# A change to a kernel

A Trainium2 kernel in Tile for eight cores. Each change is traced through the code before it is run; then its result is given, and at the end why.

## The inputs

From the reference program:

~~~python
D_MODEL = 1024
BATCH = 1
SEQ = 512
DEPTH = 2
N_META = 16
EPS = 1e-6
A_HEADS = 4
A_WIDTH = D_MODEL
A_HEAD_DIM = A_WIDTH // A_HEADS
A_CHUNK = 64
B_WIDTH = D_MODEL
B_BLOCKS = 8
B_BLOCK_DIM = B_WIDTH // B_BLOCKS
B_CONV = 4
LRU_C = 8.0
C_HEADS = D_MODEL // 128
C_QK_DIM = D_MODEL // (2 * C_HEADS)
C_V_DIM = 2 * C_QK_DIM
ROT_DIM = C_QK_DIM // 4
ROPE_THETA = 500000.0
Q_BLOCK = 128
D_FF = 4 * D_MODEL
N_AB = (DEPTH + 1) // 2
N_C = DEPTH // 2
AB_SPLITS = [A_WIDTH, A_WIDTH, A_WIDTH, A_WIDTH, A_HEADS, A_HEADS, B_WIDTH, B_WIDTH]
AB_IN = sum(AB_SPLITS)
C_SPLITS = [C_HEADS * 2 * C_QK_DIM, C_HEADS * 2 * C_QK_DIM, C_HEADS * C_V_DIM]
C_IN = sum(C_SPLITS)
kernel_name = "hybrid_mlstm_rglru_diffattn_trunk"
~~~

The reference program's inputs, by name, type and shape, before any split over the cores:

~~~text
x: bfloat16 [1, 512, 1024]
meta_tokens: bfloat16 [16, 1024]
norm_mix: bfloat16 [2, 1024]
norm_mlp: bfloat16 [2, 1024]
norm_final: bfloat16 [1024]
ab_w_in: bfloat16 [1, 1024, 6152]
ab_if_bias: bfloat16 [1, 8]
mlstm_norm: bfloat16 [1, 1024]
lru_conv_w: bfloat16 [1, 4, 1024]
lru_conv_b: bfloat16 [1, 1024]
lru_w_r: bfloat16 [1, 8, 128, 128]
lru_b_r: bfloat16 [1, 1024]
lru_w_i: bfloat16 [1, 8, 128, 128]
lru_b_i: bfloat16 [1, 1024]
lru_lambda: bfloat16 [1, 1024]
ab_w_out: bfloat16 [1, 2048, 1024]
c_w_in: bfloat16 [1, 1024, 3072]
c_lambda: bfloat16 [1, 4, 64]
c_subln: bfloat16 [1, 128]
c_w_out: bfloat16 [1, 1024, 1024]
mlp_w1: bfloat16 [2, 1024, 4096]
mlp_w2: bfloat16 [2, 4096, 1024]
~~~

## The kernel

This version passes the check below. Parts that the changes do not touch are left out, as marked.

~~~python
import contextlib
import math
import ml_dtypes
import numpy as np
import concourse.bass as bass
from concourse import mybir
G8 = [list(range(8))]
BF = mybir.dt.bfloat16
F32 = mybir.dt.float32
ACT = mybir.ActivationFunctionType
ALU = mybir.AluOpType
AX = mybir.AxisListType
T = 528
NM = 16
HT = 264
QW = 272
HS = (256, 272)
CS = (256, 128, 144)
CO = (0, 256, 384)
SEQ = 512
D = 1024
KT = 8
EPS = 1e-6
LAM_INIT = 0.8 - 0.6 * math.exp(-0.3 * 1)
NEG = -1e30
# ... lines 26 to 44 left out
def _tables():
# ... lines 46 to 58 left out
    ang = np.arange(T, dtype=np.float32)[None, :] * inv[:, None]
    cos = np.ones((128, T), np.float32)
    sin = np.zeros((128, T), np.float32)
    rot = np.zeros((128, 128), np.float32)
# ... lines 63 to 78 left out
def kernel(tc, ins, outs):
# ... lines 80 to 82 left out
    V, S, PE, GP, SP = nc.vector, nc.scalar, nc.tensor, nc.gpsimd, nc.sync
# ... lines 84 to 86 left out
    with contextlib.ExitStack() as stk:
        wp = stk.enter_context(tc.sbuf_pool(name="w", bufs=1))
        hp_ = stk.enter_context(tc.sbuf_pool(name="h", bufs=1))
        mix = contextlib.ExitStack()
        ap = mix.enter_context(tc.sbuf_pool(name="a0", bufs=1))
        rp = mix.enter_context(tc.sbuf_pool(name="r0", bufs=2))
        def W(shape, name, dt=BF):
            return wp.tile(shape, dt, name=name)
        def A(shape, name, dt=F32, tag=None):
            return ap.tile(shape, dt, name=name, tag=tag or name)
        def Hh(n, name, tag=None):
            return [hp_.tile([128, m], F32, name=f"{name}{p}", tag=f"{tag or name}{p}") for p, m in enumerate(n)]
        S.preload_act_table_set("natural_log_exp_and_others")
        x = ins["x"]
        win = ins["ab_w_in"]
        def load_cols(name, off, n, src=win):
            t = W([128, KT, n], name)
            SP.dma_start(out=t[:], in_=src[0, :, bass.ds(off, n)].rearrange("(k p) c -> p k c", p=128))
            return t
# ... lines 106 to 115 left out
        S.dma_start(out=grow[:], in_=ins["norm_mix"][0, :].rearrange("(k p) -> k p", p=128))
# ... lines 117 to 150 left out
        SP.dma_start(out=xs[0:16, 4, :], in_=x[0, 496:512, bass.ds(pid * 128, 128)])
        w1, w2 = [], []
        def load_mlp(l):
            a = W([128, KT, 512], f"w1_{l}")
# ... lines 155 to 162 left out
            SP.dma_start(out=b[:, 2:4, :], in_=ins["mlp_w2"][l, 256:512, :].rearrange("(k p) c -> p k c", p=128))
            w1.append(a)
            w2.append(b)
        load_mlp(0)
# ... lines 167 to 180 left out
        SP.dma_start(out=wco[:], in_=ins["c_w_out"][0].rearrange("(k p) c -> p k c", p=128))
        ones = W([128, 128], "ones")
        V.memset(ones[:], 1.0)
        ones8 = W([8, 128], "ones8", F32)
        V.memset(ones8[:], 1.0 / D)
# ... lines 186 to 191 left out
        def mm(ps, pairs):
            n = len(pairs)
            for i, (l, r) in enumerate(pairs):
                PE.matmul(ps, lhsT=l, rhs=r, start=(i == 0), stop=(i == n - 1))
        def rpow(o, i, e=-0.5):
            S.activation(o, i, ACT.Ln, bias=epsc[0:o.shape[0], :])
            S.activation(o, o, ACT.Exp, scale=e)
        def rsq(o, i):
            S.activation(o, i, ACT.Abs_reciprocal_sqrt, bias=epsc[0:o.shape[0], :])
        mps = contextlib.ExitStack()
        psum = mps.enter_context(tc.psum_pool(name="ps0", bufs=4))
        def P2():
            return psum.tile([128, 2, 512], F32, name="ps")
        def both(w_):
            ps = P2()
            for p in range(2):
                mm(ps[:, p, 0:HT], [(w_(k), hnT[:, k, HT * p:HT * p + HT]) for k in range(KT)])
            return ps
        def own(w_):
            ps = P2()
            for c in range(2):
                mm(ps[:, c, 0:QW], [(w_[:, k, 128 * c:128 * c + 128], hnq[:, k, :]) for k in range(KT)])
            return ps
        def h2v(t):
            return t.rearrange("p (a b) -> p a b", a=2)
        c0 = math.sqrt(2.0 / math.pi)
        KN = [128, 128, 128, 128, 16]
        ET = mybir.EngineType
# ... lines 220 to 225 left out
        def warm0(n):
            for _ in range(n):
                PE.matmul(wps[:, 0, :], lhsT=ones[:], rhs=wsrc[:], start=True, stop=True)
        gT = A([128, KT, 1], "gT", BF)
        hnT = A([128, KT, T], "hnT", BF)
# ... lines 231 to 234 left out
        pp = psum.tile([128, 2, 1024], BF, name="ps")
# ... lines 236 to 240 left out
        def rows(i):
            n = KN[i]
            junk = rp.tile([128, D], BF, name="junk")
            sts[i] = rp.tile([128, 2], F32, name="st", bufs=5)
            if i == 2:
                V.scalar_tensor_tensor(out=junk[0:n, :], in0=xr[i][0:n, :], scalar=1.0 / D, in1=xr[i][0:n, :], op0=ALU.mult, op1=ALU.mult,
                                       accum_out=sts[i][0:n, 0:1])
            else:
                S.activation(junk[0:n, :], xr[i][0:n, :], ACT.Square, scale=1.0 / 32, accum_out=sts[i][0:n, 0:1])
            rpow(sts[i][0:n, 1:2], sts[i][0:n, 0:1])
        def turn_rows(i):
            n = KN[i]
            hr = rp.tile([128, D], BF, name="hr")
            V.tensor_scalar_mul(hr[0:n, :], xr[i][0:n, :], sts[i][0:n, 1:2])
            tps[i] = psum.tile([128, KT, 256], BF, name="ps")
            for k in range(KT):
                PE.transpose(tps[i][:, k, 0:n], hr[0:n, 128 * k:128 * k + 128], ident[0:n, 0:n])
        def put_rows(i):
            n = KN[i]
            m = 4 if i == 3 else KT
            V.tensor_mul(hnT[:, 0:m, 128 * i:128 * i + n], tps[i][:, 0:m, 0:n], gT[:, 0:m].to_broadcast([128, m, n]))
            for k in range(m, KT):
                S.activation(hnT[:, k, 128 * i:128 * i + n], tps[i][:, k, 0:n], ACT.Copy, scale=gTf[:, k:k + 1])
# ... lines 264 to 282 left out
        def gates(p):
            mm(gps[:, p, 0:HT], [(wgr[:, k, :, :].rearrange("p a b -> p (a b)"), hnT[:, k, HT * p:HT * p + HT]) for k in range(KT)])
# ... lines 285 to 290 left out
        pp = psum.tile([128, 2, 1024], BF, name="ps")
# ... lines 292 to 297 left out
        F = A([128, T], "F")
        Gt = A([128, T], "Gt")
        M = A([128, T], "M")
# ... lines 301 to 329 left out
        S.copy(h2v(gx[:]), gtp[:, :, 0:HT])
        S.preload_act_table_set("exp_and_others")
        cps = P2()
        for p in range(2):
# ... lines 334 to 348 left out
        for ps, w_ in ((rps, wr), (ips, wi)):
            for p in range(2):
                PE.matmul(ps[:, p, 0:HT], lhsT=w_[:], rhs=xcb[:, HT * p:HT * p + HT], start=True, stop=True)
        Ti = A([128, T], "Ti")
        Tr = A([128, T], "Tr")
# ... lines 354 to 364 left out
        S.activation(gg[:], gg[:], ACT.Tanh)
        S.preload_act_table_set("natural_log_exp_and_others")
        kps = [both(lambda k, c=c: wk[:, k, 128 * c:128 * c + 128]) for c in range(2)]
        gcol = A([128, 5], "gcol")
        ar = A([128, 5, QW], "ar")
        em = A([128, QW], "em")
        def decay(i):
            n = KN[i]
            V.scalar_tensor_tensor(out=ar[0:n, i, :], in0=nmq[0:n, :], scalar=gcol[0:n, i:i + 1], in1=cap[0:n, i, :], op0=ALU.add, op1=ALU.min)
        for i in range(5):
            n = KN[i]
            jk = rp.tile([128, 128], F32, name="jk")
# ... lines 377 to 398 left out
        with tc.collective(replica_groups=G8, shared_outs=[ya_all[0][:], ya_all[1][:], yb_all[:]], sems=3) as cc:
# ... lines 400 to 410 left out
            def inner(j):
                ps = P2()
                m = 2 if j < 2 else 1
                for i in range(2 * j, 2 * j + m):
                    n = KN[i]
                    mm(ps[0:n, i - 2 * j, 0:QW], [(kT[:, c, 128 * i:128 * i + n], qT[:, c, :]) for c in range(2)])
                n = KN[2 * j]
                sl = slice(2 * j, 2 * j + m)
                V.scalar_tensor_tensor(out=sd[0:n, sl, :], in0=ps[0:n, 0:m, 0:QW], scalar=1.0 / 16,
                                       in1=Dm[0:n, sl, :], op0=ALU.mult, op1=ALU.mult)
            def vals(i0, i1):
                ps = P2()
                n = KN[i0]
                ps_v = ps[:].rearrange("p a (b v) -> p (a b) v", b=2)
                for i in range(i0, i1):
                    mm(ps_v[0:n, i - i0, :], [(hnT[:, k, 128 * i:128 * i + n], wv[:, k, :]) for k in range(KT)])
                S.copy(vv[0:n, i0:i1, :], ps_v[0:n, 0:i1 - i0, :])
# ... lines 428 to 437 left out
            vlt = psum.tile([128, 2 * D], BF, name="ps")
# ... lines 439 to 442 left out
            num = [P2(), P2()]
            mm(den[:, 0, 0:QW], [(ones[0:KN[i], :], sd[0:KN[i], i, :]) for i in range(5)])
            for c in range(2):
                mm(num[c][:, 0, 0:QW], [(vv[0:KN[i], i, 128 * c:128 * c + 128], sd[0:KN[i], i, :]) for i in range(5)])
# ... lines 447 to 458 left out
            ps = P2()
            mm(ps[:, 0, 0:QW], [(ident[:], rin2[:])] + [(ones[:], sqa[:, c, :]) for c in range(2)])
            ra = A([128, QW], "ra")
            S.activation(ra[:], ps[:, 0, 0:QW], ACT.Ln)
# ... lines 463 to 470 left out
        lv4 = lvb[:].rearrange("p (a b) -> p a b", a=4)
        V.tensor_mul(lp[:, 0, :], lv4[:, 0, :], lv4[:, 1, :])
        V.tensor_mul(lp[:, 1, :], lv4[:, 2, :], lv4[:, 3, :])
        ls = W([128, 2], "ls", F32)
        V.tensor_reduce(out=ls[:], in_=lp[:], axis=AX.X, op=ALU.add)
        le = W([128, 2], "le", F32)
        S.activation(le[:], ls[:], ACT.Exp)
        S.preload_act_table_set("abs_reciprocal_sqrt_and_small")
        nlam = W([128, 1], "nlam", F32)
        V.tensor_sub(nlam[:], le[:, 1:2], le[:, 0:1])
        V.tensor_scalar_add(nlam[:], nlam[:], -LAM_INIT)
        l0.close()
        mps.close()
        mix.close()
        ap = stk.enter_context(tc.sbuf_pool(name="a1", bufs=1, reuse_waits="tile"))
        rp = stk.enter_context(tc.sbuf_pool(name="r1", bufs=2, reuse_waits="tile"))
        stk.enter_context(tc.manual_schedule(engines={ET.PE, ET.Activation, ET.DVE}))
        L1 = (256, 256)
        def pair(lead, name, ns, dt=BF):
            return [A(lead + [n], f"{name}{p}", dt) for p, n in enumerate(ns)]
        def gathered(name, ns):
            return pair([128, 8], name + "_all", ns), pair([8], name + "_ss", ns, F32)
        psx = contextlib.ExitStack()
        psum = psx.enter_context(tc.psum_pool(name="ps1", bufs=7, reuse_waits="tile"))
        wbank = psum.tile([128, 512], F32, name="wb", bufs=1)
        def bank(dt=F32):
            return psum.tile([128, 512 if dt == F32 else 1024], dt, name="ps")
        def warm(n):
            for _ in range(n):
                PE.matmul(wbank[:, 0:512], lhsT=ident[:], rhs=w1[0][:, 0, :], start=True, stop=True)
        def bcast(dst, src, pat, **kw):
            sem = sems.pop()
            inc = cc.remote_dma_broadcast_einops(dst[:], src[:], remote_sem=sem, **{kw.get("how", "repeat"): pat})
            cc.wait_inc(sem, inc, acquire=[dst[:]])
        class Norm:
            def __init__(self, name, ns, bufs):
                self.ns, self.all, self.ss, self.sq = ns, bufs[0], bufs[1], {}
                self.hg, self.row = pair([128], name + "_hg", ns), pair([1], name + "_row", ns, F32)
            def send(self, p, h, gcol):
                V.tensor_scalar_mul(self.hg[p][:], h, gcol)
                bcast(self.all[p], self.hg[p], "R p f -> S p R f")
            def squares(self, p, h):
                self.sq[p] = rp.tile([128, QW], BF, name="sq")
                S.activation(self.sq[p][:, 0:self.ns[p]], h, ACT.Square)
            def send_ss(self, p, vec=True):
                n = self.ns[p]
                ps = bank()
                PE.matmul(ps[0:1, 0:n], lhsT=ones[:, 0:1], rhs=self.sq[p][:, 0:n], start=True, stop=True)
                V.tensor_copy(self.row[p][:], ps[0:1, 0:n]) if vec else S.copy(self.row[p][:], ps[0:1, 0:n])
                bcast(self.ss[p], self.row[p], "R p f -> S (R p) f")
            def rstd(self, p, out_):
                n = self.ns[p]
                ps = bank()
                PE.matmul(ps[:, 0:n], lhsT=ones8[:], rhs=self.ss[p][:], start=True, stop=True)
                rsq(out_, ps[:, 0:n])
        class Mlp:
            def __init__(self, l, ns, order, chunks, recv):
                self.l, self.ns, self.recv, self.chunks = l, ns, recv, chunks
                self.x, self.y = order
                self.act = pair([128, 4], "act_", ns)
                self.part = pair([128, 8], "part_", [c[2] for c in chunks])
                self.rb = pair([128], "rb_", ns, F32)
            def up(self, p, fs, nrm):
                n = self.ns[p]
                pss = [bank() for _ in fs]
                for ps, f in zip(pss, fs):
                    mm(ps[:, 0:n], [(w1[self.l][:, k, 128 * f:128 * f + 128], nrm.all[p][:, k, :]) for k in range(KT)])
                if 0 in fs:
                    nrm.rstd(p, self.rb[p][:])
                for ps, f in zip(pss, fs):
                    rl = rp.tile([128, QW], BF, name="rl")
                    V.scalar_tensor_tensor(out=rl[:, 0:n], in0=ps[:, 0:n], scalar=0.0, in1=self.rb[p][:], op0=ALU.max, op1=ALU.mult)
                    S.activation(self.act[p][:, f, :], rl[:, 0:n], ACT.Square)
            def down(self, j, dts):
                p, o, n = self.chunks[j]
                pss = [bank() for _ in dts]
                for lo_, hi_ in ((0, 3), (3, 4)):
                    for ps, dt_ in zip(pss, dts):
                        for f in range(lo_, hi_):
                            PE.matmul(ps[:, 0:n], lhsT=w2[self.l][:, f, 128 * dt_:128 * dt_ + 128], rhs=self.act[p][:, f, o:o + n],
                                      start=(f == 0), stop=(f == 3))
                for ps, dt_ in zip(pss, dts):
                    if dt_ % 2:
                        V.tensor_copy(self.part[j][:, dt_, :], ps[:, 0:n])
                    else:
                        S.copy(self.part[j][:, dt_, :], ps[:, 0:n])
            def exchange(self, j):
                bcast(self.recv[j], self.part[j], "R p S f -> S p R f", how="rearrange")
            def run(self, nrm, fold):
                x_, y_ = self.x, self.y
                self.up(x_, (0, 1), nrm)
                if self.l == 0:
                    load_mlp(1)
                self.up(x_, (2,), nrm)
                self.up(x_, (3,), nrm)
                self.up(y_, (0,), nrm)
                for dt_ in range(8):
                    self.down(0, [dt_])
                self.exchange(0)
                for f in range(1, 4):
                    self.up(y_, (f,), nrm)
                fold = iter(fold)
                next(fold)
                self.down(1, [0, 1, 2])
                next(fold)
                for dt_ in range(3, 8):
                    self.down(1, [dt_])
                self.exchange(1)
                for dt_ in range(8):
                    self.down(2, [dt_])
                    if dt_ == 5:
                        next(fold)
                self.exchange(2)
        n1 = Norm("n1", HS, gathered("n1", HS))
        h1 = Hh(HS, "h1")
        ops = [bank() for p in range(2)]
        for p in range(2):
            for i in range(2 * p, 2 + 3 * p):
                n, o = KN[i], 128 * i - 256 * p
                PE.matmul(ops[p][:, o:o + n], lhsT=xs[0:n, i, :], rhs=ident[0:n, 0:n], start=(i == 2 * p), stop=False)
            for c in range(8):
                PE.matmul(ops[p][:, 0:HS[p]], lhsT=wout[:, 8 + c, :], rhs=yb_all[:, c, 256 * p:256 * p + HS[p]], start=False, stop=False)
        warm(8)
        for c in range(2):
            for p in range(2):
                for hd in range(4):
                    PE.matmul(ops[p][:, 0:HS[p]], lhsT=wout[:, 2 * hd + c, :], rhs=ya_all[c][:, 2 * hd + p, 0:HS[p]], start=False, stop=(hd == 3 and c == 1))
        with tc.collective(replica_groups=G8, shared_outs=[t[:] for t in n1.all + n1.ss], sems=4) as cc:
            sems = list(cc.sems)
            for p in range(2):
                n1.send(p, ops[p][:, 0:HS[p]], pf[:, NM0:NM0 + 1])
                n1.squares(p, ops[p][:, 0:HS[p]])
            for p in range(2):
                n1.send_ss(p)
            for p in range(2):
                S.copy(h1[p][:], ops[p][:, 0:HS[p]])
        warm(3)
        FS = (256, 128, 128)
        recv0 = pair([128, 8], "recv0_", CS)
        n2 = Norm("n2", CS, gathered("n2", CS))
        yc_all = pair([128, 8], "yc_all", L1)
        n3 = Norm("n3", L1, gathered("n3", L1))
        recv1 = pair([128, 8], "recv1_", FS)
        fin_all = [A([128, 8, 65 * n // 128], f"fin_all{j}", F32) for j, n in enumerate(FS)]
        shared = recv0 + n2.all + n2.ss + yc_all + n3.all + n3.ss + recv1 + fin_all
        cc = stk.enter_context(tc.collective(replica_groups=G8, shared_outs=[t[:] for t in shared], sems=len(shared)))
        sems = list(cc.sems)
        m0 = Mlp(0, HS, (0, 1), ((0, 0, 256), (1, 0, 128), (1, 128, 144)), recv0)
        g2 = pf[:, NX1:NX1 + 1]
        h2 = Hh(CS, "h2")
        def total0(j):
            n = CS[j]
            p, o, _ = m0.chunks[j]
            ps = bank()
            mm(ps[:, 0:n], [(ident[:], recv0[j][:, r, :]) for r in range(8)])
            V.tensor_add(h2[j][:], ps[:, 0:n], h1[p][:, o:o + n])
            n2.send(j, h2[j][:], g2)
            n2.squares(j, h2[j][:])
        def fold0():
            total0(0)
            yield
            n2.send_ss(0)
            yield
            yield
        m0.run(n1, fold0())
        rb2 = pair([128], "rbc", CS, F32)
        identf = A([128, 128], "identf", F32)
        V.tensor_copy(identf[:], ident[:])
        qf = A([128, 640], "qf", BF)
        kf = A([128, T], "kf", BF)
        vc = A([128, 5, 129], "vc", BF)
        V.memset(vc[:, :, 128:129], 1.0)
        qz = A([128, 2, 4, 16], "qz", BF)
        kz = A([128, 2, 16], "kz", BF)
        V.memset(qz[:], 0.0)
        V.memset(kz[:], 0.0)
        et = [A([16, 2, 128], f"et{i}", BF) for i in range(4)]
        for i in range(4):
            V.memset(et[i][:], 0.0)
        rcol = A([128, 5], "rcol")
        def proj(w_, p):
            ps = bank()
            mm(ps[:, 0:CS[p]], [(w_[:, k, :], n2.all[p][:, k, :]) for k in range(KT)])
            return ps
        def rope(ps, p, sc):
            n = CS[p]
            sl = slice(CO[p], CO[p] + n)
            ca = rp.tile([128, QW], BF, name="ca")
            cb = rp.tile([128, QW], BF, name="cb")
            V.scalar_tensor_tensor(out=ca[:, 0:n], in0=ps[:, 0:n], scalar=sc, in1=cosb[:, sl], op0=ALU.mult, op1=ALU.mult)
            V.scalar_tensor_tensor(out=cb[:, 0:n], in0=ps[:, 0:n], scalar=sc, in1=sinb[:, sl], op0=ALU.mult, op1=ALU.mult)
            return ca, cb
        def turn(cs, p):
            n = CS[p]
            ps = bank()
            mm(ps[:, 0:n], [(ident[:], cs[0][:, 0:n]), (rot[:], cs[1][:, 0:n])])
            return ps
        def scaled(ps, p, dst):
            n = CS[p]
            V.tensor_mul(dst[:, CO[p]:CO[p] + n], ps[:, 0:n], rb2[p][:])
        def rcols(blocks):
            ps = bank()
            for p, b, col in blocks:
                o, n = 128 * b - CO[p], KN[b]
                PE.matmul(ps[0:n, col:col + 1], lhsT=n2.ss[p][:, o:o + n], rhs=ones8[:, 0:1], start=True, stop=True)
            c0_, c1_ = blocks[0][2], blocks[-1][2] + 1
            rsq(rcol[:, c0_:c1_], ps[:, c0_:c1_])
        def values(p, b, ps=None):
            o, n = 128 * b - CO[p], KN[b]
            ps = bank() if ps is None else ps
            mm(ps[0:n, 0:128], [(n2.all[p][:, k, o:o + n], wcv[:, k, :]) for k in range(KT)])
            return b, n, ps
        def values_out(v_, vec=False):
            b, n, ps = v_
            if vec:
                V.tensor_scalar_mul(vc[0:n, b, 0:128], ps[0:n, 0:128], rcol[0:n, b:b + 1])
            else:
                S.activation(vc[0:n, b, 0:128], ps[0:n, 0:128], ACT.Copy, scale=rcol[0:n, b:b + 1])
        q0z = A([128, 2, 128], "q0z", BF)
        V.memset(q0z[:], 0.0)
        q0 = proj(wcq, 0)
        cq = rope(q0, 0, 0.125)
        total0(1)
        k0 = proj(wck, 0)
        n2.send_ss(1)
        total0(2)
        ck = rope(k0, 0, 1.0)
        v0 = values(0, 0)
        n2.rstd(0, rb2[0][:])
        n2.send_ss(2)
        rcols([(0, 0, 0), (0, 1, 1)])
        q0, k0 = turn(cq, 0), turn(ck, 0)
        q1, k1 = proj(wcq, 1), proj(wck, 1)
        scaled(q0, 0, qf)
        scaled(k0, 0, kf)
        cq, ck = rope(q1, 1, 0.125), rope(k1, 1, 1.0)
        n2.rstd(1, rb2[1][:])
        q2, k2 = proj(wcq, 2), proj(wck, 2)
        q1, k1 = turn(cq, 1), turn(ck, 1)
        cq, ck = rope(q2, 2, 0.125), rope(k2, 2, 1.0)
        values_out(v0)
        v1 = values(0, 1)
        n2.rstd(2, rb2[2][:])
        scaled(q1, 1, qf)
        scaled(k1, 1, kf)
        q2, k2 = turn(cq, 2), turn(ck, 2)
        scaled(q2, 2, qf)
        scaled(k2, 2, kf)
        values_out(v1)
        rcols([(1, 2, 2), (2, 3, 3), (2, 3, 4), (2, 4, 4)])
        S.preload_act_table_set("natural_log_exp_and_others")
        for c in range(2):
            cs = slice(64 * c, 64 * c + 64)
            V.tensor_copy(kz[cs, c, :], kf[cs, 512:528])
            V.tensor_copy(qz[cs, c, :, :], qf[cs, 128:640].rearrange("p (i q) -> p i q", i=4)[:, :, 0:16])
        psx.close()
        yc = pair([128], "yc", L1)
        with tc.psum_pool(name="psa", bufs=1, reuse_waits="tile") as psa:
            sa, st, whole, po, dg, e, o, so, eb = {}, {}, {}, {}, {}, {}, {}, {}, {}
            def two(ap_):
                return ap_.rearrange("p (c k) -> p c k", c=2)
            def scores(i):
                q_ = 16 + 128 * i
                nk = min(128 * i + 144, 512)
                if i == 0:
                    sa[0] = psa.tile([128, 512], F32, name="sa0", tag="pd")[:, 0:288].rearrange("p (c k) -> p c k", c=2)
                    for c in range(2):
                        PE.matmul(sa[0][:, c, :], lhsT=q0z[:, c, :], rhs=kf[:, 0:144], start=(c == 0), stop=False)
                    PE.matmul(sa[0], lhsT=ident[:], rhs=caus[:, 0:144].unsqueeze(1).to_broadcast([128, 2, 144]), start=False, stop=True)
                    return
                ps = sa[i] = psa.tile([128, 2, 512], F32, name="sa", bufs=2)
                for c in range(2):
                    cs = slice(64 * c, 64 * c + 64)
                    PE.matmul(ps[:, c, 0:nk], lhsT=qf[cs, q_:q_ + 128], rhs=kf[cs, 0:nk], start=True, stop=False)
                for c in range(2):
                    PE.matmul(ps[:, c, 128 * i:nk], lhsT=ident[:], rhs=caus[:, 0:nk - 128 * i], start=False, stop=True)
                if i == 3:
                    po[3] = psa.tile([128, 512], F32, name="po")
                    ex = two(po[3][:, 260:292])
                    PE.matmul(ex, lhsT=qf[:, q_:q_ + 128], rhs=kz[:], start=True, stop=False)
                    PE.matmul(ex, lhsT=ident[:], rhs=caus[:, 128:144].unsqueeze(1).to_broadcast([128, 2, 16]), start=False, stop=True)
            def maxima(i):
                nk = min(128 * i + 144, 512)
                nm = rp.tile([128, 2], F32, name="nm")
                V.tensor_reduce(out=nm[:], in_=sa[i][:, :, 0:nk], axis=AX.X, op=ALU.max, negate=True)
                if i == 3:
                    nx = rp.tile([128, 2], F32, name="nx")
                    V.tensor_reduce(out=nx[:], in_=two(po[3][:, 260:292]), axis=AX.X, op=ALU.max, negate=True)
                    V.tensor_tensor(out=nm[:], in0=nm[:], in1=nx[:], op=ALU.min)
                dg[i] = rp.tile([128, 2, 128], BF, name="dg")
                for c in range(2):
                    V.tensor_scalar_mul(dg[i][:, c, :], ident[:], nm[:, c:c + 1])
            def turned(i):
                q_ = 16 + 128 * i
                whole[i] = psa.tile([128, 2, 512], F32, name=f"st{i}", tag=("sa", "st", "sa", "st")[i], bufs=1 if i % 2 else 2)
                sT = st[i] = whole[i][:, :, 0:128 * (i + 1)]
                for b in range(i + 1):
                    for c in range(2):
                        cs = slice(64 * c, 64 * c + 64)
                        PE.matmul(sT[:, c, 128 * b:128 * b + 128], lhsT=kf[cs, 128 * b:128 * b + 128], rhs=qf[cs, q_:q_ + 128],
                                  start=(b == 0), stop=False)
                for c in range(2):
                    PE.matmul(sT[:, c, 128 * i:128 * i + 128], lhsT=ident[:], rhs=caus[:, 144:272], start=False, stop=False)
            def tri_of(i):
                return two(po[3][0:16, 300:332] if i == 3 else whole[i][0:16, 0, 480:512])
            def weights(i):
                w_ = 128 * (i + 1)
                sT = st[i]
                tr = tri_of(i)
                PE.matmul(tr, lhsT=kf[:, w_:w_ + 16], rhs=qz[:, :, i, :], start=(i == 3), stop=False)
                PE.matmul(tr, lhsT=ident[0:16, 0:16], rhs=tri[:].unsqueeze(1).to_broadcast([16, 2, 16]), start=False, stop=False)
                PE.matmul(tr, lhsT=ones[:, 0:16], rhs=dg[i][:, :, 112:128], start=False, stop=(i == 3))
                for c in range(2):
                    PE.matmul(sT[:, c, 0:w_].rearrange("p (b q) -> p b q", q=128), lhsT=ones[:],
                              rhs=dg[i][:, c, :].unsqueeze(1).to_broadcast([128, i + 1, 128]), start=False, stop=True)
                e[i] = rp.tile([128, 2, 512], BF, name="e", bufs=2)
                for c in range(2):
                    S.activation(e[i][:, c, 0:w_], sT[:, c, 0:w_], ACT.Exp)
                S.activation(et[i][:, :, 112:128], tr, ACT.Exp)
            def mix_values(i):
                if i == 2:
                    po[2] = psa.tile([128, 512], F32, name="po2", tag="pd")
                elif i == 1:
                    po[1] = psa.tile([128, 512], F32, name="po1", tag="sa", bufs=2)
                elif i == 0:
                    whole[4] = psa.tile([128, 2, 512], F32, name="po0", tag="st")
                    po[0] = whole[4][:, 0, :]
                for c in range(2):
                    mm(po[i][:, 129 * c:129 * c + 129], [(e[i][:, c, 128 * b:128 * b + 128], vc[:, b, :]) for b in range(i + 1)]
                       + [(et[i][:, c, :], vc[0:16, i + 1, :])])
            def weighed(i):
                l0_, l1_ = po[i][:, 128:129], po[i][:, 257:258]
                t1 = rp.tile([128, 128], F32, name="t1")
                V.tensor_scalar(out=t1[:], in0=po[i][:, 129:257], scalar1=l0_, scalar2=nlam[:], op0=ALU.mult, op1=ALU.mult)
                ll = rp.tile([128, 2], F32, name="ll")
                V.tensor_scalar(out=ll[:, 0:1], in0=l0_, scalar1=l1_, scalar2=math.sqrt(EPS), op0=ALU.mult, op1=ALU.mult)
                o[i] = rp.tile([128, 128], F32, name="o")
                V.scalar_tensor_tensor(out=o[i][:], in0=po[i][:, 0:128], scalar=l1_, in1=t1[:], op0=ALU.mult, op1=ALU.add)
                V.tensor_mul(ll[:, 1:2], ll[:, 0:1], ll[:, 0:1])
                eb[i] = ll[:, 1:2]
            def power(i):
                jo = rp.tile([128, 128], BF, name="jo")
                so[i] = rp.tile([128, 1], F32, name="so")
                S.activation(jo[:], o[i][:], ACT.Square, scale=1.0 / math.sqrt(128.0), accum_out=so[i][:])
            def rnorm(i):
                S.activation(so[i][:], so[i][:], ACT.Ln, bias=eb[i])
                S.activation(so[i][:], so[i][:], ACT.Exp, scale=-0.5)
            def subnorm(i):
                yq = rp.tile([128, 128], BF, name="yq")
                V.tensor_scalar_mul(yq[:], o[i][:], so[i][:])
                PE.transpose(po[i][:, 340:404].bitcast(BF), yq[:], ident[:])
            def put(i):
                S.activation(yc[i // 2][:, 128 * (i % 2):128 * (i % 2) + 128], po[i][:, 340:404].bitcast(BF), ACT.Copy, scale=sub_s[:])
            def warm1(n):
                for _ in range(n):
                    PE.matmul(whole[4][:, 1, :], lhsT=ones[:], rhs=w1[0][:, 0, :], start=True, stop=True)
            scores(3)
            scores(2)
            pv = psa.tile([128, 512], F32, name="pv", tag="pd")
            v2, v3, v4 = values(1, 2, pv[:, 256:384]), values(2, 3, pv[:, 0:128]), values(2, 4, pv[:, 128:256])
            maxima(3)
            turned(3)
            maxima(2)
            for c in range(2):
                cs = slice(64 * c, 64 * c + 64)
                S.copy(q0z[cs, c, :], qf[cs, 16:144])
            values_out(v2)
            values_out(v3)
            values_out(v4)
            weights(3)
            scores(1)
            turned(2)
            maxima(1)
            weights(2)
            scores(0)
            maxima(0)
            mix_values(3)
            turned(1)
            weighed(3)
            power(3)
            rnorm(3)
            weights(1)
            mix_values(2)
            turned(0)
            weighed(2)
            power(2)
            rnorm(2)
            weights(0)
            subnorm(3)
            mix_values(1)
            subnorm(2)
            weighed(1)
            put(3)
            power(1)
            put(2)
            bcast(yc_all[1], yc[1], "R p f -> S p R f")
            mix_values(0)
            rnorm(1)
            weighed(0)
            power(0)
            warm1(3)
            subnorm(1)
            rnorm(0)
            warm1(2)
            put(1)
            subnorm(0)
            put(0)
            S.preload_act_table_set("abs_reciprocal_sqrt_and_small")
            bcast(yc_all[0], yc[0], "R p f -> S p R f")
        psum = psx.enter_context(tc.psum_pool(name="ps2", bufs=7, reuse_waits="tile"))
        wbank = psum.tile([128, 512], F32, name="wb", bufs=1)
        h3 = Hh(L1, "h3")
        gm = pf[:, NM1:NM1 + 1]
        yps = {p: bank() for p in (1, 0)}
        for p, a, b, c, o in ((1, 0, 112, 1, 16), (1, 112, 256, 2, 0), (0, 0, 240, 0, 16), (0, 240, 256, 1, 0)):
            PE.matmul(yps[p][:, a:b], lhsT=identf[:], rhs=h2[c][:, o:o + b - a], start=(a == 0), stop=False)
        warm(5)
        for p in (1, 0):
            ps = yps[p][:, 0:256]
            for c in range(8):
                PE.matmul(ps, lhsT=wco[:, c, :], rhs=yc_all[p][:, c, :], start=False, stop=(c == 7))
            if p == 0:
                n3.send_ss(1, False)
            n3.send(p, ps, gm)
            n3.squares(p, ps)
            if p:
                warm(2)
        n3.send_ss(0)
        for p in (1, 0):
            S.copy(h3[p][:], yps[p][:, 0:256])
        warm(4)
        m1 = Mlp(1, L1, (1, 0), ((1, 0, 256), (0, 128, 128), (0, 0, 128)), recv1)
        fin = [A([128, 65 * n // 128], f"fin{j}", F32) for j, n in enumerate(FS)]
        fps = {}
        def residual(j):
            p, o, n = m1.chunks[j]
            ps = fps[j] = bank()
            for t in range(n // 128):
                PE.matmul(ps[:, 128 * t:128 * t + 128], lhsT=h3[p][:, o + 128 * t:o + 128 * t + 128], rhs=identf[:], start=(t == 0), stop=False)
        def total1(j):
            n = FS[j]
            m = n // 128
            ps = fps[j]
            for t in range(m):
                for r in range(8):
                    PE.matmul(ps[:, 128 * t:128 * t + 128], lhsT=recv1[j][:, r, 128 * t:128 * t + 128], rhs=ident[:], start=False, stop=(t == m - 1 and r == 7))
            sc = rp.tile([128, 2], F32, name="fms")
            for t in range(m):
                jo = rp.tile([128, 128], BF, name="jo")
                S.activation(jo[:], ps[:, 128 * t:128 * t + 128], ACT.Square, scale=1.0 / 32, accum_out=sc[:, t:t + 1])
            V.tensor_tensor(out=fin[j][:, 0:64 * m].bitcast(BF).rearrange("p (t d) -> p t d", t=m), in0=ps[:, 0:n].rearrange("p (t d) -> p t d", t=m),
                            in1=gfb[:].unsqueeze(1).to_broadcast([128, m, 128]), op=ALU.mult)
            V.tensor_copy(fin[j][:, 64 * m:65 * m], sc[:, 0:m])
            bcast(fin_all[j], fin[j], "R p f -> S p R f")
        rfs = {}
        def rows_rstd(j):
            m = FS[j] // 128
            ms = rp.tile([128, 2], F32, name="ms")
            V.tensor_reduce(out=ms[:, 0:m], in_=fin_all[j][:, :, 64 * m:65 * m].rearrange("p r m -> p m r"), axis=AX.X, op=ALU.add)
            rfs[j] = rf = rp.tile([128, 2], F32, name="rf")
            rsq(rf[:, 0:m], ms[:, 0:m])
        def store(j):
            p, o, n = m1.chunks[j]
            rf = rfs[j]
            for t in range(n // 128):
                i = 2 * p + o // 128 + t
                ot = wp.tile([128, 8, 128], BF, name=f"ot{i}", tag=("wq", "wk", "wv", "wo")[i])
                V.tensor_scalar_mul(ot[:], fin_all[j][:, :, 64 * t:64 * t + 64].bitcast(BF), rf[:, t:t + 1])
                SP.dma_start(out=out[0, 128 * i:128 * i + 128, :], in_=ot[:].rearrange("p r d -> p (r d)"))
        def fold1():
            residual(0)
            total1(0)
            yield
            residual(1)
            yield
            rows_rstd(0)
            yield
        m1.run(n3, fold1())
        residual(2)
        total1(1)
        store(0)
        warm(4)
        total1(2)
        rows_rstd(1)
        store(1)
        rows_rstd(2)
        store(2)
        psx.close()
~~~

## The check

Each version is built for the chip and then run in the instruction-level simulator with its race detector on. The run must end, and the outputs must be finite and agree with the reference within bounds. A version can fail by a data race, a semaphore race, a deadlock, NaN or inf, wrong values, a read of memory that it has not written, or a refusal by the build. The simulator fills memory that was never written with NaN and refuses most reads of bytes that still belong to an earlier tile. Tile gives a tile its slot at its first write; tiles of one tag take their slots in the order in which the code first writes them, while other ready work may be reordered; a deadlock over slots is found when the kernel is built. The race detector takes semaphore waits and drains, with what follows from them, as order. Queue order serves between TensorE's matmuls and transposes, except in the row-tile case below; on another engine it does not order a compute instruction's write after an earlier compute instruction's read, whatever the distance. It also counts as data races, when nothing orders them, two engines on one PSUM bank and 32-partition quadrant, reads included; two matmuls from different row tiles of one tiling mode into one bank and quadrant; and two Pool instructions in which different Q7 cores both read or both write the same 16 partitions, the cores being counted from each operand's start partition. A wait on an engine's compute instruction covers its earlier compute instructions. Most reads of SBUF or PSUM bytes last written under another tensor's name are refused, padding included.

## Change 1, to the kernel above

~~~diff
--- before.py
+++ after.py
@@ -668,8 +668,7 @@
         def scaled(ps, p, dst):
             n = CS[p]
             V.tensor_mul(dst[:, CO[p]:CO[p] + n], ps[:, 0:n], rb2[p][:])
-        def rcols(blocks):
-            ps = bank()
+        def rcols(blocks, ps):
             for p, b, col in blocks:
                 o, n = 128 * b - CO[p], KN[b]
                 PE.matmul(ps[0:n, col:col + 1], lhsT=n2.ss[p][:, o:o + n], rhs=ones8[:, 0:1], start=True, stop=True)
@@ -698,7 +697,7 @@
         v0 = values(0, 0)
         n2.rstd(0, rb2[0][:])
         n2.send_ss(2)
-        rcols([(0, 0, 0), (0, 1, 1)])
+        rcols([(0, 0, 0), (0, 1, 1)], wbank)
         q0, k0 = turn(cq, 0), turn(ck, 0)
         q1, k1 = proj(wcq, 1), proj(wck, 1)
         scaled(q0, 0, qf)
@@ -717,8 +716,7 @@
         scaled(q2, 2, qf)
         scaled(k2, 2, kf)
         values_out(v1)
-        rcols([(1, 2, 2), (2, 3, 3), (2, 3, 4), (2, 4, 4)])
-        S.preload_act_table_set("natural_log_exp_and_others")
+        warm(2)
         for c in range(2):
             cs = slice(64 * c, 64 * c + 64)
             V.tensor_copy(kz[cs, c, :], kf[cs, 512:528])
@@ -793,8 +791,7 @@
                 elif i == 1:
                     po[1] = psa.tile([128, 512], F32, name="po1", tag="sa", bufs=2)
                 elif i == 0:
-                    whole[4] = psa.tile([128, 2, 512], F32, name="po0", tag="st")
-                    po[0] = whole[4][:, 0, :]
+                    po[0] = psa.tile([128, 512], F32, name="po0", tag="st")
                 for c in range(2):
                     mm(po[i][:, 129 * c:129 * c + 129], [(e[i][:, c, 128 * b:128 * b + 128], vc[:, b, :]) for b in range(i + 1)]
                        + [(et[i][:, c, :], vc[0:16, i + 1, :])])
@@ -823,18 +820,21 @@
                 S.activation(yc[i // 2][:, 128 * (i % 2):128 * (i % 2) + 128], po[i][:, 340:404].bitcast(BF), ACT.Copy, scale=sub_s[:])
             def warm1(n):
                 for _ in range(n):
-                    PE.matmul(whole[4][:, 1, :], lhsT=ones[:], rhs=w1[0][:, 0, :], start=True, stop=True)
+                    PE.matmul(wst[:, 0, :], lhsT=ones[:], rhs=w1[0][:, 0, :], start=True, stop=True)
             scores(3)
             scores(2)
             pv = psa.tile([128, 512], F32, name="pv", tag="pd")
-            v2, v3, v4 = values(1, 2, pv[:, 256:384]), values(2, 3, pv[:, 0:128]), values(2, 4, pv[:, 128:256])
+            v2 = values(1, 2, pv[:, 256:384])
+            rcols([(1, 2, 2), (2, 3, 3), (2, 3, 4), (2, 4, 4)], pv[:, 400:408])
+            values_out(v2)
+            S.preload_act_table_set("natural_log_exp_and_others")
+            v3, v4 = values(2, 3, pv[:, 0:128]), values(2, 4, pv[:, 128:256])
             maxima(3)
             turned(3)
             maxima(2)
             for c in range(2):
                 cs = slice(64 * c, 64 * c + 64)
                 S.copy(q0z[cs, c, :], qf[cs, 16:144])
-            values_out(v2)
             values_out(v3)
             values_out(v4)
             weights(3)
@@ -868,10 +868,11 @@
             rnorm(1)
             weighed(0)
             power(0)
+            wst = psa.tile([128, 2, 512], F32, name="wst", tag="sa", bufs=2)
             warm1(3)
             subnorm(1)
             rnorm(0)
-            warm1(2)
+            warm1(1)
             put(1)
             subnorm(0)
             put(0)
@@ -882,19 +883,18 @@
         h3 = Hh(L1, "h3")
         gm = pf[:, NM1:NM1 + 1]
         yps = {p: bank() for p in (1, 0)}
-        for p, a, b, c, o in ((1, 0, 112, 1, 16), (1, 112, 256, 2, 0), (0, 0, 240, 0, 16), (0, 240, 256, 1, 0)):
-            PE.matmul(yps[p][:, a:b], lhsT=identf[:], rhs=h2[c][:, o:o + b - a], start=(a == 0), stop=False)
-        warm(5)
+        parts = {1: ((0, 112, 1, 16), (112, 256, 2, 0)), 0: ((0, 240, 0, 16), (240, 256, 1, 0))}
         for p in (1, 0):
             ps = yps[p][:, 0:256]
+            for a, b, c, o in parts[p]:
+                PE.matmul(yps[p][:, a:b], lhsT=identf[:], rhs=h2[c][:, o:o + b - a], start=(a == 0), stop=False)
+            warm(2 * p)
             for c in range(8):
                 PE.matmul(ps, lhsT=wco[:, c, :], rhs=yc_all[p][:, c, :], start=False, stop=(c == 7))
             if p == 0:
                 n3.send_ss(1, False)
             n3.send(p, ps, gm)
             n3.squares(p, ps)
-            if p:
-                warm(2)
         n3.send_ss(0)
         for p in (1, 0):
             S.copy(h3[p][:], yps[p][:, 0:256])
~~~

### Trace

1. Hunks in order.
 - `rcols(blocks, ps)`: the PSUM tile becomes a parameter; `ps = bank()` goes.
 - The first `rcols` uses `wbank` (ps1, tag `wb`, one bank).
 - The second `rcols` and the preload of the log/exp set leave the place before `psx.close()`; `warm(2)` takes it.
 - `po[0]` becomes [128, 512] in tag `st`; `whole[4]` disappears.
 - `warm1` writes `wst[:, 0, :]`.
 - The second `rcols` writes into `pv[:, 400:408]` between `v2` and `v3`; `values_out(v2)` and the preload follow it.
 - `wst`, [128, 2, 512], tag `sa`, is new; the second `warm1` count is 1.
 - The layer-1 residual matmuls move inside `for p in (1, 0)`, with `warm(2 * p)`.

2. First `rcols` on `wbank`. Which tile does the name mean at that call? `wbank` is rebound only at the ps2 pool, so it is the ps1 tile. Trips: (0,0,0) writes `wbank[0:128, 0:1]` from `n2.ss[0][:, 0:128]`; (0,1,1) writes column 1 from columns 128:256. K is 8, M is 128, both from row 0, so there are no two row tiles. The second `start=True` clears bits of the bank but, as the Trainium skill's PSUM page states, not data, so column 0 survives. `rsq(rcol[:, 0:2], wbank[:, 0:2])` reads exactly the two written columns.

3. Can a warming matmul overwrite `wbank` before ScalarE reads it, or collide with that read? The next writer is the new `warm(2)`, on the same tile. Tile records the read and makes the write wait; same-bank pairs of two engines in one tensor are serialized. The earlier writers are `warm` calls on TensorE, with K=128 rather than another row tile of the K=8 mode, and queue order holds there. Closed by the tile being shared under one name.

4. Second `rcols`, target `pv[:, 400:408]`. Columns by hand: (1,2,2): o = 256-256 = 0, n = 128, pv column 402. (2,3,3): o = 384-384 = 0, n = 128, column 403. (2,3,4): n = 128, column 404. (2,4,4): o = 512-384 = 128, n = 16, column 404 again, partitions 0:16, start=True, so overwritten. `c0_, c1_` = 2, 5; `rsq` reads pv columns 402:405 on 128 partitions, every one written. No unwritten cell is read: the (2,3,4) entry fills partitions 16 to 127.

5. Does `rcols` harm `v2`, which lies at pv 256:384 in the same bank? `values(1, 2, ...)` has issued all eight matmuls with stop before `rcols` starts, so the cleared bits belong to a finished group, and the data stays. The ranges 256:384 and 402:405 are disjoint. `values_out(v2)` multiplies by `rcol[0:128, 2:3]`, written by the `rsq` just before it; Tile orders that read after write.

6. `v3` and `v4` now start after ScalarE has two reads of the bank outstanding. Question: a collision between TensorE and ScalarE? Both reads and both writes name `pv`, so TensorE waits for `rsq` and `values_out(v2)`. Does that wait close a cycle? ScalarE's `rsq` needs only `rcols`, which sits earlier on TensorE than `v3`; ScalarE's earlier work (`values_out(v1)`, the `rsq` for `rb2[2]`) needs TensorE work earlier still. `scores(3)` and `scores(2)` precede and need only `qf`, `kf`, `kz` and the drained ps1 banks. The chain runs forward. v3 spans 0:128 with n = 128, v4 spans 128:256 with n = 16, each read back at its own n.

7. Activation tables. Is `Abs_reciprocal_sqrt` still in the active set at the moved `rsq`? The last preload before it is `abs_reciprocal_sqrt_and_small`, ahead of layer 0's exchange; the log/exp preload now comes after `rsq` and `values_out(v2)`. Copy is filler in every set. The first Exp is in `weights(3)`, after the preload. ScalarE is under `manual_schedule`, so this order stands.

8. `rcol` in the earlier phase: `values_out(v0)` and `values_out(v1)` use columns 0 and 1, supplied by the first `rcols`. No reader of columns 2:5 is left before the moved call. `n2.ss[1]` and `n2.ss[2]` were already received for `n2.rstd(1, ...)` and `n2.rstd(2, ...)`.

9. Tag `st`, bufs 1: `whole[3]`, `whole[1]`, then `po0`. A one-bank tile in a two-bank slot fits. Accesses to `po[0]`: 0:258 written by `mix_values(0)`, 340:404 by `subnorm(0)` as 128 bf16 columns; `weighed` reads 0:258 and `put` reads 340:404. All below 512, all under the name `po0`. `whole[4]` has no remaining reader: `tri_of` takes i in 0, 1, 2.

10. Tag `sa`, bufs 2, in order of first write: sa(3), sa(2), sa(1), `st2`, `st0`, `po1`, `wst`. With slots A and B: sa3 A, sa2 B, sa1 A after `maxima(3)`, st2 B after `maxima(2)`, st0 A after `maxima(1)`, po1 B after the Exps of `weights(2)`, wst A after the Exps of `weights(0)`. Could `wst` wait for `po1`, whose last accesses `subnorm(1)` and `put(1)` come after `warm1(3)`? That would be a deadlock. Slot A, however, frees when the ScalarE reads of `st[0]` and its `tri_of(0)` end, and `weights(0)` stands well before `power(0)`. `mix_values(0)`, earlier on TensorE, needs those Exps anyway. No cycle.

11. PSUM total in psa: pd 1, sa 2×2, st 2, po 1, which is 8 banks, as before. `warm1` writes 512 fp32 columns, one bank, never read. The name `wst` is bound before the first `warm1` call.

12. The residual hunk. p = 1: `yps[1][:, 0:112]` from `h2[1][:, 16:128]`, start=True; `[112:256]` from `h2[2][:, 0:144]`, start False onto cleared bits, so it overwrites. `warm(2)` goes to the separate ps2 `wbank`. Eight `wco` matmuls then accumulate, the last with stop. p = 0: `h2[0][:, 16:256]` into 0:240, `h2[1][:, 0:16]` into 240:256, `warm(0)`, then eight more. Every column gets one residual before the `wco` sums.

13. First writes of tag `ps` in ps2: yps[1], yps[0], then the bank inside `n3.send_ss(1, False)`: three of seven, in creation order. ScalarE and VectorE read yps[1] while TensorE writes yps[0], a different bank. The sends keep their order: `n3.send(1)`, `send_ss(1)`, `send(0)`, `send_ss(0)`; `sems.pop()` matches.

14. Weighing: no suspicion survived. The riskiest new access is the `rsq` read of pv 402:405 between `v2` and `v3`; the line `rcols([(1, 2, 2), (2, 3, 3), (2, 3, 4), (2, 4, 4)], pv[:, 400:408])` fills all those cells, and the shared tile name orders the reads. Next comes `wst`, closed by the early end of `weights(0)`. The forecast is that the version passes.

Verdict before the run: it passes the check (chance of passing: 90 in 100).

### Result

The version passed the check.

## Why change 1 passed

A near version deadlocked:

~~~text
concourse.bass_interp.DeadlockException: Deadlock detected!
Core 0, ins I-1339, BassTilePoolBoundary (release boundary of pool ps1) from kernel.py::725 deadlocked waiting for instruction I-1359, InstMatmult from kernel.py::675 to complete in instruction I-1339
Core 0, ins I-1339, BassTilePoolBoundary (release boundary of pool ps1) from kernel.py::725 deadlocked waiting for instruction I-1360, InstMatmult from kernel.py::675 to complete in instruction I-1339
Core 0, ins I-1339, BassTilePoolBoundary (release boundary of pool ps1) from kernel.py::725 deadlocked waiting for instruction I-1363, InstActivation from kernel.py::200 to complete in instruction I-1339
[cut]
~~~

From that version to this one:

~~~diff
--- before.py
+++ after.py
@@ -669,6 +669,5 @@
             n = CS[p]
             V.tensor_mul(dst[:, CO[p]:CO[p] + n], ps[:, 0:n], rb2[p][:])
-        def rcols(blocks):
-            ps = wbank
+        def rcols(blocks, ps):
             for p, b, col in blocks:
                 o, n = 128 * b - CO[p], KN[b]
@@ -699,5 +698,5 @@
         n2.rstd(0, rb2[0][:])
         n2.send_ss(2)
-        rcols([(0, 0, 0), (0, 1, 1)])
+        rcols([(0, 0, 0), (0, 1, 1)], wbank)
         q0, k0 = turn(cq, 0), turn(ck, 0)
         q1, k1 = proj(wcq, 1), proj(wck, 1)
@@ -718,5 +717,5 @@
         scaled(k2, 2, kf)
         values_out(v1)
-        v2 = values(1, 2, wbank[:, 128:256])
+        warm(2)
         for c in range(2):
             cs = slice(64 * c, 64 * c + 64)
@@ -826,5 +825,6 @@
             scores(2)
             pv = psa.tile([128, 512], F32, name="pv", tag="pd")
-            rcols([(1, 2, 2), (2, 3, 3), (2, 3, 4), (2, 4, 4)])
+            v2 = values(1, 2, pv[:, 256:384])
+            rcols([(1, 2, 2), (2, 3, 3), (2, 3, 4), (2, 4, 4)], pv[:, 400:408])
             values_out(v2)
             S.preload_act_table_set("natural_log_exp_and_others")
~~~

The place most likely to break is the second `rcols` call, now after `psx.close()`. That close ends pool ps1, which owns `wbank`, and `scores(3)` and `scores(2)` already write tiles of the new pool psa.

The near version called `rcols` there with `ps = wbank`, a ps1 tile, and had also placed `v2` in `wbank[:, 128:256]` for a later `values_out(v2)`. Its message says the release boundary I-1339 of pool ps1, raised at `psx.close()`, waits for I-1359 and I-1360, matmuls of the `rcols` line, and for I-1363, the activation in `rsq`. The boundary thus waited for instructions that the code places after it. Their side of the cycle is cut; likely the matmuls stood behind the boundary, or behind `scores` matmuls needing ps1 banks, in the order that `manual_schedule` fixes.

In the passing version every `wbank` access of ps1, the first `rcols` and `warm(2)` included, precedes the close. `pv[:, 256:384]` and `pv[:, 400:408]` belong to psa. The deciding rule, that a pool's release waits for the accessors of its tiles, later ones included, is read from the message; Tile's release of a single tile likewise depends on all its accessors. The `rsq` still finds its table already loaded and needs no further table load, because the log/exp preload moved behind it.

On a chip. No chip run of this version is shown, and a pass in the simulator leaves that open.

The trace in hindsight. The forecast was right. Steps 2 and 4 place the two `rcols` targets correctly, in ps1 before the close and in `pv` after it, but no step asks whether any ps1 tile is still used after `psx.close()`. Step 6 merely assumes "the drained ps1 banks". Step 6 is also false in "need only `qf`, `kf`, `kz`": both `scores` calls read `ident` and `caus` too. Its "needs only `rcols`" omits `epsc`, the bias of `rsq`. Neither slip opens a cycle. Step 9's "`tri_of` takes i in 0, 1, 2" is false too: `weights(3)` calls `tri_of(3)`, but that call uses `po[3]` and no `whole` tile, so the conclusion about `whole[4]` stands. Recounted, the slot order of step 10, the 8 banks of step 11 and the columns 402:405 of step 4 hold. The pass settles the doubts about `pv` collisions and about `wst` waiting on `po1`, for the simulator.

To carry over. When a use of a PSUM tile moves across the close of its pool, check that no access to that pool's tiles stays behind the close, especially where later pools need its banks and the engine order is fixed by hand.
